# A change to a kernel

A Trainium2 kernel in Tile. Each change is traced through the code before it is run; then its result is given, and at the end why.

## The inputs

From the reference program:

~~~python
D_MODEL = 1024
BATCH = 1
SEQ = 256
DEPTH = 2
CTX_LEN = 256
GRID_W = 64
N_MOD = 9
EPS = 1e-6
FFN_RESIDUAL = 0.5
D_FF = 2816
HEAD_DIM = 64
ROPE_PAIRS = HEAD_DIM // 4
ROPE_THETA = 10000.0
BLOCK = 128
A_HEADS = 8
A_KV = 2
WINDOW = 128
B_HEADS = 8
B_KV = 2
C_HEADS = 4
C_HEAD_DIM = 128
C_CONV = 5
MLSTM_CHUNK = 64
F_BIAS_LO = 3.0
F_BIAS_HI = 6.0
A_WIDTH = A_HEADS * HEAD_DIM
A_KV_WIDTH = A_KV * HEAD_DIM
B_WIDTH = B_HEADS * HEAD_DIM
B_KV_WIDTH = B_KV * HEAD_DIM
C_WIDTH = C_HEADS * C_HEAD_DIM
BRANCH_WIDTH = 512
N_BRANCH = 3
IN_SIZES = (A_WIDTH, A_KV_WIDTH, A_KV_WIDTH, B_WIDTH, B_KV_WIDTH, B_KV_WIDTH, C_WIDTH, C_WIDTH, C_WIDTH, C_WIDTH, 4 * C_HEADS, N_BRANCH * D_MODEL)
IN_WIDTH = sum(IN_SIZES)
kernel_name = 'hybrid_diffusion_trunk'
_drawn_inputs = setup_inputs
def setup_inputs(seed: int = 0) -> dict:
    key = jax.random.key(seed)
    ks = jax.random.split(key, 20)
    f32 = jnp.float32
    def nrm(k, shape, scale):
        return jax.random.normal(k, shape, f32) * scale
    L = DEPTH
    i_bias = nrm(ks[15], (L, 2, C_HEADS), 0.1)
    f_bias = jnp.linspace(F_BIAS_LO, F_BIAS_HI, C_HEADS, dtype=f32) + nrm(ks[16], (L, 2, C_HEADS), 0.1)
    return {
        'x': nrm(ks[0], (BATCH, SEQ, D_MODEL), 1.0),
        'c': nrm(ks[1], (BATCH, D_MODEL), 1.0),
        'ctx': nrm(ks[2], (BATCH, CTX_LEN, D_MODEL), 1.0),
        'c_ctx': nrm(ks[3], (D_MODEL,), 1.0),
        'w_ada': nrm(ks[4], (L, D_MODEL, N_MOD * D_MODEL), 0.5 * D_MODEL ** -0.5),
        'b_ada': nrm(ks[5], (L, N_MOD * D_MODEL), 0.01),
        'norm_g': 1.0 + nrm(ks[6], (L, 6, D_MODEL), 0.02),
        'ffn_w_gate': nrm(ks[7], (L, 2, D_MODEL, D_FF), D_MODEL ** -0.5),
        'ffn_w_up': nrm(ks[8], (L, 2, D_MODEL, D_FF), D_MODEL ** -0.5),
        'ffn_w_down': nrm(ks[9], (L, 2, D_FF, D_MODEL), D_FF ** -0.5),
        'w_in': nrm(ks[10], (L, D_MODEL, IN_WIDTH), D_MODEL ** -0.5),
        'attn_sink': nrm(ks[11], (L, A_HEADS), 0.5),
        'qk_norm_g': 1.0 + nrm(ks[12], (L, 2, HEAD_DIM), 0.02),
        'conv_w': nrm(ks[13], (L, C_CONV, 2 * C_WIDTH), C_CONV ** -0.5),
        'conv_b': nrm(ks[14], (L, 2 * C_WIDTH), 0.01),
        'mlstm_gate_b': jnp.stack([i_bias, f_bias], axis=2).reshape(L, 4 * C_HEADS),
        'mlstm_norm_g': 1.0 + nrm(ks[17], (L, C_WIDTH), 0.02),
        'w_branch': nrm(ks[18], (L, N_BRANCH, BRANCH_WIDTH, D_MODEL), BRANCH_WIDTH ** -0.5),
        'w_out': nrm(ks[19], (L, D_MODEL, D_MODEL), D_MODEL ** -0.5),
    }
def setup_inputs(seed=0):
    import zlib
    import numpy as np
    out = dict(_drawn_inputs(seed))
    spreads = {}
    factors = {'norm_g': 3.604,
     'attn_sink': 8.0,
     'qk_norm_g': 8.0,
     'conv_b': 50.845,
     'mlstm_norm_g': 7.449}
    for name, (base, spread) in spreads.items():
        noise = np.random.default_rng([zlib.crc32(name.encode()), seed]).standard_normal(out[name].shape)
        drawn = base * np.exp(spread * noise) if base else spread * noise
        out[name] = __import__('jax').numpy.asarray(drawn.astype(out[name].dtype))
    for name, factor in factors.items():
        out[name] = (out[name] * factor).astype(out[name].dtype)
    return out
~~~

## The kernel

This version passes the check below. Parts that the changes do not touch are left out, as marked.

~~~python
import math
from contextlib import ExitStack, nullcontext
import numpy as np
import concourse.bass as bass
import concourse.tile as tile
from concourse import mybir
from concourse._compat import with_exitstack
F32 = mybir.dt.float32
F32R = mybir.dt.float32r
BF16 = mybir.dt.bfloat16
I32 = mybir.dt.int32
AF = mybir.ActivationFunctionType
ALU = mybir.AluOpType
AX = mybir.AxisListType
P = 128
# ... lines 16 to 26 left out
C_QA, C_KA, C_VA, C_QB, C_KB, C_VB, C_QM, C_KM, C_VM, C_OM, C_GM, C_GL = (
# ... lines 28 to 32 left out
PAIRS = [(i, j) for i in range(4) for j in range(i + 1)]
PAIR_IX = {p: n for n, p in enumerate(PAIRS)}
N_SLOT = 13
SLOT = 2064
URGENT = 400
N_RAW = 4
N_HI = 5
LA_DMA = 3
N_T512 = 8
ATT_LAG = 2
TURN = 2
# ... lines 44 to 51 stand in the diff
LA_CVT = 2
LA_END = 1
PRE = 4
HELD = 2
class Builder:
    def __init__(self, ctx, tc, a):
        self.tc, self.nc, self.a = tc, tc.nc, a
        pool = lambda name, bufs, **kw: ctx.enter_context(tc.tile_pool(name=name, bufs=bufs, **kw))
# ... lines 60 to 65 left out
        self.pp = pool("psum", 8, space=bass.MemoryType.PSUM)
# ... lines 67 to 73 left out
    def psum(self):
        return self.pp.tile([P, 512], F32, tag="ps", name=self.nm("ps"))
    def slot(self, shape, dt=F32):
        return self.sp.tile(shape, dt, tag="slot", name=self.nm("slot"))
# ... lines 78 to 87 left out
    def unit_src(self, key):
# ... lines 89 to 108 left out
        if kind == "fm":
            _, l, j = key
            return a["w_fm"][l, j], (NK, P), True
        if kind == "br":
            _, l, n, jp = key
            return a["w_br"][l, n, jp], (4, 256), True
        if kind == "out":
            _, l, n, ks = key
            src = a["w_out"][l, ks[0] * P:(ks[-1] + 1) * P, n * 512:(n + 1) * 512]
# ... lines 118 to 123 stand in the diff
        src, shape, split = self.unit_src(key)
        n = int(np.prod(shape))
        if key[0] == "ada0":
            raw = self.slot([P, *shape])
            for q in range(2):
                self.nc.sync.dma_start(raw[:, q], src[:, q])
            return raw, shape, split
# ... lines 131 to 145 left out
    def run_tasks(self, tasks):
        keys = [k for t in tasks for k in t[0]]
        raws, ready = {}, {}
        nd = ncv = pos = 0
        for ks, fn, *rest in tasks:
            use = pos + len(ks)
            want = min(len(keys), use + (rest[0] if rest else LA_CVT))
            while ncv < want:
                while nd <= ncv:
                    raws[nd] = self.dma_unit(keys[nd])
                    nd += 1
                ready[ncv] = self.cvt_unit(raws.pop(ncv))
                ncv += 1
            while nd < min(len(keys), ncv + LA_DMA):
                raws[nd] = self.dma_unit(keys[nd])
                nd += 1
            fn([ready.pop(i) for i in range(pos, use)])
# ... lines 163 to 177 left out
    def rsqrt(self, ss, n, scale):
# ... lines 179 to 181 left out
        v.tensor_scalar(out=x, in0=ss, scalar1=-0.5 * scale, scalar2=-0.5 * EPS, op0=ALU.mult, op1=ALU.add)
        v.tensor_scalar(out=y.bitcast(I32), in0=x.bitcast(I32), scalar1=-0.5, scalar2=RSQRT_SEED,
                        op0=ALU.mult, op1=ALU.add)
        for _ in range(3):
# ... lines 186 to 190 left out
            v.scalar_tensor_tensor(out=y, in0=t, scalar=1.5, in1=y, op0=ALU.add, op1=ALU.mult)
        return y
    def consts(self):
        nc, a, cp = self.nc, self.a, self.cp
        def load(name, shape, src):
            t = cp.tile(shape, F32, name=name)
            nc.scalar.dma_start(t, src)
            return t
        self.sc = load("sc", [P, NK, 32], a["cT"])
# ... lines 200 to 205 stand in the diff
        self.load_x(0, nc.scalar)
        self.ada_consts(0)
    def load_x(self, s, eng):
        eng.dma_start(self.X[s], self.a[("x", "ctx")[s]].rearrange("(b p) d -> p b d", p=P))
    def more_consts(self):
        nc, a, cp = self.nc, self.a, self.cp
        def load(name, shape, src):
# ... lines 213 to 223 left out
        nc.vector.tensor_copy(self.identr, self.ident)
# ... lines 225 to 228 left out
    def load_layer(self, name, shape, src, bufs=1):
# ... lines 230 to 232 left out
    def ada_consts(self, l):
        lp = self.lp
        self.L[l] = dict(
# ... lines 236 to 239 left out
            G=[self.dp.tile([2, D], F32, name=f"gate{l}{k}") for k in range(3)])
# ... lines 241 to 265 left out
    def ada_first(self, h):
        nc, v = self.nc, self.nc.vector
        st = {}
        def mk(k):
            def fn(units):
                if k == 0:
                    st["ps"] = self.psum()
                ps = st["ps"]
                for q in range(2):
                    for m in range(2):
                        r = 64 * q + 32 * m
                        nc.tensor.matmul(ps[r:r + 32, :], self.sc[:, k + q, :], units[0][:, q, m, :],
                                         start=(k == 0), stop=(k == NK - 2), skip_group_check=True)
                if k < NK - 2:
                    return
                src = self.ada_turn(self.ada_row(ps)).rearrange("p (i q m r) -> p q m i r", i=4, q=2, m=2)
                M = self.L[0]
                halves = lambda t: t[:, 0:4].rearrange("p (m h) i -> p h m i", h=2)[:, h]
                for s in range(2):
                    o = halves(M["modT"][:, :, :, s])
                    v.tensor_tensor(out=o, in0=src[:, 0, :, :, s], in1=halves(M["bT"]), op=ALU.add)
                    v.tensor_tensor(out=o, in0=src[:, 1, :, :, s], in1=o, op=ALU.add)
                    v.scalar_tensor_tensor(out=M["A"][:, 0, 4 * h:4 * h + 4, s], in0=M["modT"][:, 2 + h, :, s], scalar=1.0,
                                           in1=M["ngT"][:, 0, 4 * h:4 * h + 4], op0=ALU.add, op1=ALU.mult)
            return fn
        return [([("ada0", h, k)], mk(k), 0 if h else LA_CVT) for k in range(0, NK, 2)]
    def ada_tasks(self, l, ms):
        nc, v = self.nc, self.nc.vector
        out, due = [], []
        def block(m):
            st = {}
            def product(k):
                def fn(units):
# ... lines 299 to 302 left out
                    for s in range(2):
                        c, acc = self.sc[:, k, s:s + 1], st["acc"][s]
                        if k == 0:
                            v.tensor_scalar(out=acc, in0=units[0], scalar1=c, scalar2=None, op0=ALU.mult)
                        else:
                            v.scalar_tensor_tensor(out=acc, in0=units[0], scalar=c, in1=acc, op0=ALU.mult, op1=ALU.add)
                return fn
            def reduce(_):
                ps = st["ps"] = self.psum()
# ... lines 312 to 325 left out
        for m in ms:
            products, ends = block(m)
            for k, fn in enumerate(products):
                out.append(([("ada", l, m, k)], fn))
                if k in (1, PUT) and due:
                    out.append(([], due.pop(0)))
            due = ends
        return out + [([], fn) for fn in due]
    def ada_row(self, ps):
        row = self.t512()
        self.copy(row, ps)
        return row
    def ada_turn(self, row):
        pt = self.psum()
        for i in range(4):
            self.nc.tensor.transpose(pt[:, i * P:(i + 1) * P], row[:, i * P:(i + 1) * P], self.ident)
        return pt
    def ada_put(self, l, m, src):
# ... lines 344 to 346 left out
        v.tensor_tensor(out=M["modT"][:, sl], in0=src, in1=M["bT"][:, sl, :].unsqueeze(3).to_broadcast([P, 2, 4, 2]),
                        op=ALU.add)
        if m % 3 == 1:
# ... lines 350 to 352 left out
            for s in range(2):
                v.scalar_tensor_tensor(out=A[:, :, :, s], in0=M["modT"][:, sl, :, s], scalar=1.0,
                                       in1=ng, op0=ALU.add, op1=ALU.mult)
    def ada_gate(self, l, k, ps):
        nc, v = self.nc, self.nc.vector
        row, b, g = (self.t512() for _ in range(3))
        half = lambda x, j: x[j * 512:(j + 1) * 512].partition_broadcast(1)
        for j in range(2):
            for s in range(2):
# ... lines 362 to 365 left out
                v.tensor_tensor(out=o, in0=ps[r:r + 1, :], in1=b[r:r + 1, :], op=ALU.add)
# ... lines 367 to 369 left out
    def gate_task(self, l, k, streams):
        def fn(_):
            G = self.slot([P, 2, D])
# ... lines 373 to 376 left out
    def prenorm_stat(self, tbs, st):
# ... lines 378 to 384 left out
        for q, tb in enumerate(tbs):
# ... lines 386 to 390 left out
    def prenorm(self, l, k, s, st, c2s=range(4)):
        nc = self.nc
        M = self.L[l]
        if "hi" not in st:
            st["hi"] = [self.slot([P, 4, T], F32R) for _ in range(2)]
            st["lo"] = [self.slot([P, 4, T], F32R) for _ in range(2)]
        xn = [st["xn"][2 * s + b] for b in range(2)]
        for c2 in c2s:
            pt = self.psum()
            for ci in range(2):
                c = 2 * c2 + ci
                for b in range(2):
                    o = ci * 256 + b * P
                    nc.tensor.transpose(pt[:, o:o + P], xn[b][:, c * P:(c + 1) * P], self.ident)
            h = self.t512()
            for ci in range(2):
# ... lines 407 to 410 left out
                if ci == 0 and (s == 0 or c2 % 2):
                    nc.vector.tensor_scalar(out=o, in0=p, scalar1=sc, scalar2=sh, op0=ALU.mult, op1=ALU.add)
# ... lines 413 to 419 left out
    def y_half(self, st, tb, n):
        s = tb // 2
        Y = st.setdefault("Y", {})
        if s not in Y:
            Y[s] = self.slot([P, 2, D])
        return Y[s][:, tb % 2, n * 512:(n + 1) * 512]
    def post_evac(self, st, ps, tb, n, add):
        y = self.y_half(st, tb, n)
        if add:
            self.nc.vector.tensor_tensor(out=y, in0=ps, in1=y, op=ALU.add)
        else:
            self.copy(y, ps)
    def post(self, st, ps, tbs, n, add):
        for tb in tbs:
            self.post_evac(st, ps[tb], tb, n, add)
    def closing(self, st, streams, add, keys, mm, done, turn):
        ds = {}
        ga, gb = ([0, 1], [2, 3]) if len(streams) > 1 else ([0], [1])
        def post(tbs, n, last):
            with self.urgent():
                if add:
                    for tb in tbs:
                        self.post_evac(st, ds[tb, n], tb, n, add)
                self.post_half(st, tbs, n, last, None if add else ds)
# ... lines 444 to 446 left out
        def run(tbs, n, i, u):
            for tb in tbs:
                if (tb, n) not in ds:
                    ds[tb, n] = self.psum()
                mm(ds[tb, n], tb, i, u)
        def one(tbs, i):
            def fn(units):
                if i == nu - TURN and tbs is gb and len(streams) > 1:
                    turn()
                run(tbs, 0, i, units[0])
                if i == nu - 1:
                    post(tbs, 0, tbs is gb)
                    if tbs is gb and len(streams) == 1:
                        turn()
            return ([keys[0][i]], fn)
        def both(units):
            for g in (ga, gb):
                for i, u in enumerate(units):
                    run(g, 1, i, u)
                post(g, 1, g is ga)
        nu = len(keys[0])
        out = [one(ga, i) for i in range(nu)] + [(keys[1], both)]
        la = lambda i: [max(LA_END, min(LA_CVT, nu - 1 - i))] if len(streams) == 1 else []
        return out + [(*one(gb, i), *la(i)) for i in range(nu)]
    def urgent(self, yes=True):
        return self.tc.high_priority(offset=URGENT) if yes else nullcontext()
    def post_half(self, st, tbs, n, last, ds):
# ... lines 474 to 477 left out
        src = [ds[tb, n] if ds else self.y_half(st, tb, n) for tb in tbs]
        for q in range(len(tbs)):
            nc.scalar.activation(out=self.t512(), in_=src[q], func=AF.Square, accum_out=st[key][:, n, q:q + 1])
        for q, tb in enumerate(tbs):
            nc.vector.tensor_tensor(out=self.y_half(st, tb, n), in0=src[q], in1=self.Gt[tb // 2][:, n * 512:(n + 1) * 512],
                                    op=ALU.mult)
    def post_finish(self, st, tbs):
# ... lines 485 to 489 left out
        for q, tb in enumerate(tbs):
            x = self.X[tb // 2][:, tb % 2, :]
            v.scalar_tensor_tensor(out=x, in0=st["Y"][tb // 2][:, tb % 2, :], scalar=r[:, q:q + 1], in1=x,
                                   op0=ALU.mult, op1=ALU.add)
    def ffn_tasks(self, l, i, k, streams, st, pre, done, turn, halves=None, rest=None):
        nc = self.nc
        W = 256 * len(streams)
# ... lines 497 to 499 left out
        for part, nf in enumerate(FF_PARTS):
            hs = {}
            final = part == len(FF_PARTS) - 1
            def open_hidden(hs):
                if "hi" not in hs:
                    hs["hi"] = [self.slot([P, 4, W], F32R) for _ in range(2)]
                    hs["lo"] = [self.slot([P, 4, W], F32R) for _ in range(2)]
# ... lines 507 to 510 left out
            def act(hs, f, w, ps):
                if w == 0:
                    hs["sg"] = self.t512()
                    nc.scalar.activation(out=hs["sg"][:, :W], in_=ps[:, :W], func=AF.Silu)
                    return
                hid = hs.pop("sg")
                nc.vector.tensor_tensor(out=hid[:, :W], in0=ps[:, :W], in1=hid[:, :W], op=ALU.mult)
                self.split(hs["hi"][f // 4][:, f % 4, :], hs["lo"][f // 4][:, f % 4, :], hid[:, :W])
            def gu(f, w, hs=hs):
                def fn(units):
                    open_hidden(hs)
                    ps = self.psum()
                    mms(ps, units[0], 0, W)
                    act(hs, f, w, ps)
                return fn
            def early(units, hs=hs):
                open_hidden(hs)
                pss = [self.psum() for _ in units]
                for s in streams:
                    if s:
                        pre(s)
                    for n, u in enumerate(units):
                        mms(pss[n], u, 256 * s, 256 * s + 256)
                for n in range(len(units)):
                    act(hs, n // 2, n % 2, pss[n])
            def early_half(h, s, n, hs=hs):
                def fn(units):
                    if s == n == h == 0:
                        open_hidden(hs)
                        hs["early"] = []
                    if n == 0:
                        pre(s, range(2 * h, 2 * h + 2))
                    if s == h == 0:
                        hs["early"].append((units[0], self.psum()))
                    u, ps = hs["early"][n]
# ... lines 546 to 549 left out
            first = 0
            if part == 0 and len(streams) > 1:
                first = FIRST if halves else N_HI
                keys = [("gu", l, i, q // 2, q % 2) for q in range(first)]
                if halves:
                    out += [([keys[n]], early_half(0, 0, n)) for n in range(first)]
                    out.insert(AT, ([], rest))
                    out += weave([([], early_half(0, 1, n), 0) for n in range(first)], halves)
                    out += [([], early_half(1, s, n), 0) for s in range(2) for n in range(first)]
                else:
                    out.append((keys, early))
            for q in range(first, 2 * nf):
# ... lines 562 to 565 left out
            if final:
                keys = [[("down", l, i, n, tuple(f0 + f for f in fs)) for fs in groups] for n in range(2)]
                def mm(ps, tb, ui, u, hs=hs, groups=groups, nf=nf):
                    o = (tb - tbs[0]) * P
                    for x, f in enumerate(groups[ui]):
                        lh, ll = hs["hi"][f // 4][:, f % 4, o:o + P], hs["lo"][f // 4][:, f % 4, o:o + P]
                        self.mm3(ps, lh, ll, u[0][:, x, :], u[1][:, x, :], f == 0, f == nf - 1)
                out += self.closing(st, streams, part > 0, keys, mm, done, turn)
                continue
            for n in range(2):
                ds = {}
                def down(fs, part=part, nf=nf, n=n, hs=hs, ds=ds):
                    def fn(units):
                        u = units[0]
                        if fs[0] == 0:
                            ds["ps"] = {tb: self.psum() for tb in tbs}
                        for tb in tbs:
                            o = (tb - tbs[0]) * P
                            for x, f in enumerate(fs):
# ... lines 585 to 593 left out
    def tok_tasks(self, l, name, n, kper, tbs, ms, evac):
        ds = {}
        out = []
        ngroups = NK // kper
        def mk(gi):
            ks = tuple(range(gi * kper, (gi + 1) * kper))
            def fn(units, only=None, later=None):
                u = units[0]
                for tb in only or tbs:
                    if gi == 0:
                        ds[tb] = self.psum()
                    for x, k in enumerate(ks):
                        lh = ms["hi"][k // 4][:, k % 4, tb * P:(tb + 1) * P]
                        ll = ms["lo"][k // 4][:, k % 4, tb * P:(tb + 1) * P]
                        self.mm3(ds[tb][:, :n], lh, ll, u[0][:, x, :], u[1][:, x, :], k == 0, k == NK - 1)
                    if gi == ngroups - 1:
                        if later is None:
                            evac(tb, ds[tb][:, :n])
                        else:
                            later.append((evac, tb, ds[tb][:, :n]))
            return ([("tok", l, name, ks, n)], fn)
        return [mk(g) for g in range(ngroups)]
    def by_stream(self, tasks, pre):
        def fn(units):
            later = []
            for u, (_, t) in zip(units, tasks):
                t([u], [0, 1], later)
            pre(1)
            for evac, tb, ps in later:
                evac(tb, ps)
            for u, (_, t) in zip(units, tasks):
                t([u], [2, 3])
        return [([k for ks, _ in tasks for k in ks], fn)]
    def rope(self, dst, src, nh, tb, cos, sin, out=None):
# ... lines 628 to 637 left out
        v.tensor_tensor(out=dst if out is None else out, in0=dst, in1=t, op=ALU.add)
    def q_rows(self, q, src, tb, branch, ss):
# ... lines 640 to 649 left out
        nc.vector.tensor_reduce(out=ss, in_=sq.rearrange("p (h d) -> p h d", d=64), axis=AX.X, op=ALU.add)
# ... lines 651 to 659 left out
    def q_cols(self, Q, q, tb):
        nc = self.nc
        pt = self.psum()
        for c in range(4):
            nc.tensor.transpose(pt[:, c * P:(c + 1) * P], q[:, c * P:(c + 1) * P], self.ident)
# ... lines 665 to 670 left out
    def k_rows(self, R):
# ... lines 672 to 677 left out
        nc.vector.tensor_reduce(out=ss[:, :8], in_=sq.rearrange("p b (h d) -> p (b h) d", d=64), axis=AX.X, op=ALU.add)
# ... lines 679 to 692 left out
    def k_cols(self, R):
        nc = self.nc
        k = R.pop("krows")
        R["K"] = []
        for x in range(2):
            K = self.slot([P, 4, T], F32R)
            pt = self.psum()
            for tb in range(4):
                nc.tensor.transpose(pt[:, tb * P:(tb + 1) * P], k[:, tb, x, :], self.ident)
# ... lines 702 to 708 left out
    def mixer_tasks(self, l, need_ctx, ms, pre, done, turn):
        nc = self.nc
        st = {}
        qs = [0, 1] if need_ctx else [0]
        qtb = [2 * s + b for s in qs for b in range(2)]
        W = 256 * len(qs)
        out = [([], lambda _: self.mixer_consts(l))]
        R = {}
# ... lines 717 to 720 left out
        def vv(tb, ps):
            if "gm" not in R:
                R["gm"] = self.lp.tile([P, 4, 16], F32, tag="gm", name=self.nm("gm"))
                R["V"] = self.slot([P, 4, 4, P], F32R)
# ... lines 725 to 727 left out
        def qq(x):
            def f(tb, ps):
                if f"qr{x}" not in R:
                    R[f"qr{x}"] = self.slot([P, 4, T])
# ... lines 732 to 735 left out
        def qcols(x):
            def fn(_):
                R[f"q{x}"] = [self.slot([P, 4, T], F32R) for _ in range(2)]
                if x == 1:
                    n = 8 * len(qtb)
                    r = self.rsqrt(R["qss"].rearrange("p b h -> p (b h)")[:, :n], n, 1.0 / 64)
                    R["qsc"] = self.lp.tile([P, 2, 32], F32, tag="qsc", name=self.nm("qsc"))
                    for q, f in enumerate((ATT_SCALE, -ATT_SCALE)):
                        nc.vector.tensor_scalar(out=R["qsc"][:, q, :n], in0=r, scalar1=f, scalar2=None, op0=ALU.mult)
                for tb in qtb:
                    self.q_cols(R[f"q{x}"], R[f"qr{x}"][:, tb, :], tb)
                R.pop(f"qr{x}")
            return [([], fn)]
        def spill(_):
            for s in qs:
                nc.sync.dma_start(self.spill[s], self.X[s])
            self.X = [None, None]
        def unspill(_):
            for s in qs:
                self.X[s] = self.slot([P, 2, D])
                nc.sync.dma_start(self.X[s], self.spill[s])
        def vm(tb, ps):
            if "vm" not in R:
                R["vm"] = self.slot([P, 4, 4, 129])
                nc.vector.memset(R["vm"][:, :, :, 128:129], 1.0)
            self.copy(R["vm"][:, tb, :, 0:128], ps.rearrange("p (h d) -> p h d", h=4))
        def om(tb, ps):
            g = self.t512()
            nc.scalar.activation(out=g, in_=ps, func=AF.Sigmoid)
            R.setdefault("yr", {})[tb] = self.mlstm_readout(R, tb, g)
        def put_y2(_):
            for tb in qtb:
                self.put_y(R, tb, R["yr"].pop(tb))
        one = lambda f: [([], lambda _: f(R))]
        vt = self.tok_tasks(l, "vvg", 272, 2, range(4), ms, vv)
# ... lines 771 to 777 stand in the diff
        vm_ = self.tok_tasks(l, "vm", 512, 2, range(4), ms, vm)
        if need_ctx:
            out += self.by_stream(qa + vt[:1], pre)
        else:
# ... lines 782 to 799 stand in the diff
        keys = [[("out", l, n, ks) for ks in groups] for n in range(2)]
        def mm(ps, tb, ui, u):
            for x, k in enumerate(groups[ui]):
                lh = R["uhi"][k // 4][:, k % 4, tb * P:(tb + 1) * P]
                ll = R["ulo"][k // 4][:, k % 4, tb * P:(tb + 1) * P]
                self.mm3(ps, lh, ll, u[0][:, x, :], u[1][:, x, :], k == 0, k == NK - 1)
        return out + self.closing(st, qs, False, keys, mm, done, turn)
    def conv_task(self, l, c, ms, R, need_ctx):
        nc = self.nc
        W = 512 if (need_ctx or c >= 4) else 256
        def fn(units):
            u = units[0]
            if f"cv{c // 4}" not in R:
                R[f"cv{c // 4}"] = self.slot([P, 4, T])
            ps = self.psum()
            for k in range(NK):
                self.mm3(ps[:, :W], u[0][:, k, :], u[1][:, k, :], ms["hi"][k // 4][:, k % 4, :W],
                         ms["lo"][k // 4][:, k % 4, :W], k == 0, k == NK - 1)
            o = R[f"cv{c // 4}"][:, c % 4, :W].rearrange("p (s t) -> p s t", t=256)
            x = ps[:, :W].rearrange("p (s t) -> p s t", t=256)
            nc.scalar.activation(out=o, in_=x, func=AF.Identity, scale=self.convw[:, c, 2:3], bias=self.convb[:, c:c + 1])
            for d in (-2, -1, 1, 2):
                a, b = max(0, -d), 256 - max(0, d)
                nc.vector.scalar_tensor_tensor(out=o[:, :, a:b], in0=x[:, :, a + d:b + d], scalar=self.convw[:, c, 2 + d:3 + d],
                                               in1=o[:, :, a:b], op0=ALU.mult, op1=ALU.add)
        return ([("fm", l, c)], fn)
    def silu_task(self, R, need_ctx):
        nc = self.nc
        def fn(_):
            for g in range(2):
                W = 512 if (need_ctx or g == 1) else 256
                for h in range(2):
                    t = R[f"cv{g}"][:, 2 * h:2 * h + 2, :W]
                    nc.scalar.activation(out=t, in_=t, func=AF.Silu)
        return [([], fn)]
    def put_y(self, R, tb, y):
        nc = self.nc
        if "yh2" not in R:
            R["yh2"] = self.slot([P, 4, T], F32R)
            R["yl2"] = self.slot([P, 4, T], F32R)
        pt = self.psum()
        for c in range(4):
            nc.tensor.transpose(pt[:, c * P:(c + 1) * P], y[:, c * P:(c + 1) * P], self.ident)
# ... lines 843 to 847 left out
    def attn_steps(self, qtb, R):
        nc, v = self.nc, self.nc.vector
        items = [(x, tb, s, p) for x in range(2) for tb in qtb for s in range(2) for p in range(2)]
        blk, E, ET = {}, {}, {}
        def score(i):
# ... lines 853 to 865 left out
            for e in range(2):
                c = 2 * p + e
                ps = self.psum()
# ... lines 869 to 889 left out
            if x == 0:
                t = self.small()[:, :2]
                v.tensor_tensor(out=t, in0=self.sink[:, two], in1=nm[:, two], op=ALU.add)
                nc.scalar.activation(out=t, in_=t, func=AF.Exp)
                v.tensor_tensor(out=sm[:, two], in0=sm[:, two], in1=t, op=ALU.add)
# ... lines 895 to 900 left out
        def trans(i):
# ... lines 902 to 904 left out
            e = E.pop(i)
            for j in range(nkb // 2):
                pt = self.psum()
                for n in range(4):
                    kb = 2 * j + n // 2
                    nc.tensor.transpose(pt[:, n * P:(n + 1) * P], e[n % 2][:, kb * P:(kb + 1) * P], self.ident)
# ... lines 911 to 913 left out
        def pv(i):
            x, tb, s, p = items[i]
            nkb = 4 if tb < 2 else 2
            if p == 0:
                blk[x, tb]["O"] = self.psum()
            O = blk[x, tb]["O"]
            hi, lo = ET.pop(i)
# ... lines 921 to 929 left out
            if f"y{x}" not in R:
                R[f"y{x}"] = self.slot([P, 4, T])
# ... lines 932 to 934 left out
            for e in range(2):
                v.tensor_tensor(out=R[f"y{x}"][64 * e:64 * e + 64, 2 * s:2 * s + 2, tb * P:(tb + 1) * P],
                                in0=c4(O[0:64, :])[:, :, e, :], in1=c4(t[0:64, :])[:, :, e, :], op=ALU.add)
        n = len(items)
        steps = []
        def mk(i):
            def fn(_):
                if i < n:
                    score(i)
                if 0 <= i - ATT_LAG < n:
                    trans(i - ATT_LAG)
                if 0 <= i - ATT_LAG - 1 < n:
                    pv(i - ATT_LAG - 1)
            return ([], fn)
        for i in range(n + ATT_LAG + 1):
            steps.append(mk(i))
        return steps
    def mgate_steps(self, R):
        nc, v = self.nc, self.nc.vector
        def logsig(_):
            g = self.small3([P, 4, 16], "gat")
            v.tensor_tensor(out=g, in0=R["gm"], in1=self.gateb.unsqueeze(1).to_broadcast([P, 4, 16]), op=ALU.add)
# ... lines 957 to 960 left out
            v.tensor_scalar(out=s, in0=e, scalar1=2.0, scalar2=None, op0=ALU.add)
# ... lines 962 to 965 left out
            for q in (15, 13, 11, 9, 7, 5, 3):
                v.scalar_tensor_tensor(out=pl, in0=pl, scalar=1.0 / q, in1=z, op0=ALU.add, op1=ALU.mult)
            v.scalar_tensor_tensor(out=pl, in0=pl, scalar=1.0, in1=s, op0=ALU.add, op1=ALU.mult)
            v.tensor_scalar(out=pl, in0=pl, scalar1=2.0, scalar2=None, op0=ALU.mult)
            v.scalar_tensor_tensor(out=pl, in0=f, scalar=0.0, in1=pl, op0=ALU.min, op1=ALU.subtract)
            gz = self.small3([P, 4, 4, 8], "gz")
            v.memset(gz, 0.0)
            for dr in range(2):
                v.tensor_copy(gz[:, :, dr, 4 * dr:4 * dr + 4], g[:, :, 4 * dr:4 * dr + 4])
                v.tensor_copy(gz[:, :, 2 + dr, 4 * dr:4 * dr + 4], pl[:, :, 4 * dr:4 * dr + 4])
# ... lines 976 to 982 stand in the diff
                    o = ps[:8, b * P:(b + 1) * P]
# ... lines 984 to 997 stand in the diff
                o = KR[:, 4 + PAIR_IX[i, j], :]
# ... lines 999 to 1015 stand in the diff
            v.tensor_copy(ZN[:, :, 0:4], Z[:, :, 0:4])
            v.tensor_copy(ZN[:, :, 4:8], ps2[:, :144].rearrange("p (q r) -> p q r", r=8)[:, :, 4:8])
            em = self.lp.tile([P, 4, 8], F32, tag="em", name=self.nm("em"))
            nc.scalar.activation(out=em, in_=ZN[:, 14:18, :], func=AF.Exp, scale=-1.0)
            R["ZN"], R["em"] = ZN, em
            pt = self.psum()
            nc.tensor.transpose(pt[:32, :P], ZN[:, 0:4, :].rearrange("p b r -> p (b r)"), self.ident)
# ... lines 1023 to 1029 stand in the diff
        nc, v = self.nc, self.nc.vector
        def load(_):
            R["qb"] = []
            src = self.qrow.rearrange("(b d h) t -> h b d t", b=4, d=2)
            for g in range(2):
                R["qb"].append(self.slot([P, 2, 4, 2, P]))
                for h in range(2):
                    nc.scalar.dma_start(R["qb"][g][:, h], src[2 * g + h].partition_broadcast(P))
        items = [(s, h) for h in range(4) for s in qs]
# ... lines 1039 to 1042 left out
        def scores(i):
# ... lines 1044 to 1048 left out
            for n, j in enumerate(js):
                if n % 2 == 0:
                    C["S"].append(self.psum())
                nc.tensor.matmul(C["S"][n // 2][:, (n % 2) * 256:(n % 2) * 256 + 256], R["cv1"][:, h, j * P:(j + 1) * P],
                                 R["cv0"][:, h, s * 256:s * 256 + 256], start=True, stop=True)
            C["W"] = []
            for dr in range(2):
                pairs = [(b, j) for b in range(2) for j in jset(dr, 2 * s + b)]
                Wt = self.t1024([P, len(pairs), P])
                for n, (b, j) in enumerate(pairs):
                    tb = 2 * s + b
                    src = R["qb"][h // 2][:, h % 2, BLK[dr][tb], dr, :]
                    if j == tb:
                        v.tensor_tensor(out=Wt[:, n, :], in0=src, in1=self.maskr[:, 2 * dr, :].bitcast(F32), op=ALU.add)
                        src = Wt[:, n, :]
                    px = 4 + PAIR_IX[BLK[dr][tb], BLK[dr][j]]
# ... lines 1065 to 1070 left out
                C["W"].append((pairs, Wt))
        def nums(i):
            s, h = items[i]
            C = ctxs.pop(i)
            for b in range(2):
                tb = 2 * s + b
                ps = self.psum()
                for dr in range(2):
                    pairs, Wt = C["W"][dr]
                    mine = [(n, j) for n, (bb, j) in enumerate(pairs) if bb == b]
                    for q, (n, j) in enumerate(mine):
# ... lines 1082 to 1093 left out
                v.scalar_tensor_tensor(out=hm, in0=ps[:, 129:129 + P], scalar=r[:, 1:2], in1=hm, op0=ALU.mult, op1=ALU.add)
        n = len(items)
        def mk(i):
            def fn(_):
                if i < n:
                    scores(i)
                if i >= 1:
                    nums(i - 1)
            return ([], fn)
        return [([], load)] + [mk(i) for i in range(n + 1)]
    def mlstm_readout(self, R, tb, gate):
# ... lines 1105 to 1109 left out
        v.tensor_reduce(out=ss[:, :4], in_=junk, axis=AX.X, op=ALU.add)
        r = self.rsqrt(ss[:, :4], 4, 1.0 / P)
        for h in range(4):
            sl = slice(h * P, (h + 1) * P)
            v.scalar_tensor_tensor(out=y[:, sl], in0=hm[:, h, :], scalar=r[:, h:h + 1], in1=gate[:, sl],
                                   op0=ALU.mult, op1=ALU.mult)
        return y
    def split_y(self, R, n, W):
        def fn(_):
            y = R.pop(f"y{n}")
            R[f"yh{n}"] = self.slot([P, 4, T], F32R)
            R[f"yl{n}"] = self.slot([P, 4, T], F32R)
            for h in range(2):
# ... lines 1123 to 1129 stand in the diff
        def gate(u):
            pg = self.psum()
            for k in range(NK):
                self.mm3(pg[:, :W], u[0][:, k, :], u[1][:, k, :], ms["hi"][k // 4][:, k % 4, :W],
                         ms["lo"][k // 4][:, k % 4, :W], k == 0, k == NK - 1)
            return pg[:, :W]
        def ahead(j):
            def fn(units):
                if j % 2 == 0:
                    st["pre"] = self.wp.tile([P, 2 * W], F32, tag="raw", name=self.nm("pre"), bufs=N_RAW)
# ... lines 1140 to 1145 stand in the diff
                st[j] = gate(units[0])
            return ([("fm", l, 8 + 8 * n + j)], fn)
        def mk(j):
            def fn(units):
                if n == 0 and j == 0:
                    R["u"] = [self.slot([P, 4, W]) for _ in range(2)]
                if n == 2 and j % 4 == 0:
# ... lines 1153 to 1160 stand in the diff
                    pg = st["g"][:, j % 2, :]
                g = self.t512()[:, :W]
                nc.scalar.activation(out=g, in_=pg, func=AF.Sigmoid)
                if j % 2 == 0:
                    st["br"] = units.pop(0)
                bu = st["br"]
                pz = self.psum()
                c0 = (j % 2) * P
                for k in range(4):
                    self.mm3(pz[:, :W], bu[0][:, k, c0:c0 + P], bu[1][:, k, c0:c0 + P], R[f"yh{n}"][:, k, :W],
                             R[f"yl{n}"][:, k, :W], k == 0, k == 3)
                u = R["u"][j // 4][:, j % 4, :]
                if n == 0:
                    v.tensor_tensor(out=u, in0=pz[:, :W], in1=g, op=ALU.mult)
                else:
                    v.tensor_tensor(out=g, in0=pz[:, :W], in1=g, op=ALU.mult)
# ... lines 1177 to 1191 stand in the diff
    for i, t in enumerate(a[head:head + n]):
        out.append(t)
        want = (i + 1) * len(b) // n
        out += b[q:want]
        q = want
    return out + a[head + n:]
@with_exitstack
def kernel_body(ctx: ExitStack, tc: tile.TileContext, a: dict, out: bass.AP):
    B = Builder(ctx, tc, a)
# ... lines 1201 to 1206 left out
    def pre(n):
# ... lines 1208 to 1216 left out
    def turn(n):
        return (lambda: pre(n + 1)(0)) if n < 5 else (lambda: None)
    B.consts()
    first = B.ada_first(0), B.ada_first(1)
# ... lines 1221 to 1224 left out
    tasks = first[0][:1] + [([], lambda _: stat(0))] + first[0][1:AX_]
    tasks += [([], lambda _: B.load_x(1, nc.sync))] + first[0][AX_:]
    for n, (kind, l, k) in enumerate(subs):
        if kind == "mix":
            tasks += B.mixer_tasks(l, l == 0, states[n], pre(n), done(n), turn(n))
            continue
        sub = B.ffn_tasks(l, k // 2, k, streams(n), states[n], pre(n), done(n), turn(n), first[1] if n == 0 else None, rest)
        head = 4 if n else 4 + 1 + 3 * FIRST + len(first[1])
        side = []
        if k == 0:
            side = B.ada_tasks(l, range(2, 9))
        elif l == 0:
            side = B.ada_tasks(1, range(2))
        tasks += weave(sub, side, head, 12)
    B.run_tasks(tasks)
_OUT_SHAPE = (256, 1024)
def _layout(inp):
# ... lines 1242 to 1260 left out
    qcols = np.concatenate([np.arange(h * 64, h * 64 + 64) for h in order])
    a["w_qa"] = c(w[:, :, C_QA + qcols])
    a["w_qb"] = c(w[:, :, C_QB + qcols])
# ... lines 1264 to 1268 left out
    fm = np.concatenate([w[:, :, C_QM:C_QM + 1024], w[:, :, C_GL:C_GL + 3072]], axis=2)
    a["w_fm"] = c(fm.reshape(2, NK, P, 32, P).transpose(0, 3, 2, 1, 4))
# ... lines 1271 to 1278 left out
    a["ident"] = np.eye(P, dtype=np.float32)
# ... lines 1280 to 1307 left out
~~~

## The check

Each version is built for the chip and then run in the instruction-level simulator with its race detector on. The run must end, and the outputs must be finite and agree with the reference within bounds. A version can fail by a data race, a semaphore race, a deadlock, NaN or inf, wrong values, a read of memory that it has not written, or a refusal by the build. The simulator fills memory that was never written with NaN and refuses most reads of bytes that still belong to an earlier tile. Tile gives a tile its slot at its first write; tiles of one tag take their slots in the order in which the code first writes them, while other ready work may be reordered; a deadlock over slots is found when the kernel is built.

## Change 1, to the kernel above

~~~diff
--- before.py
+++ after.py
@@ -44,8 +44,6 @@
 FIRST = 5
 AT = 3
 QC = 1
-VA, VB = 1, 2
-VL = 1, 1, 2
 PUT = 5
 AX_ = 3
 QB = 4
@@ -118,6 +116,7 @@
             return src.rearrange("(k p) c -> p k c", p=P), (len(ks), 512), True
         if kind == "pre":
             _, n, jp, w = key
+            self.stored.remove((n, jp))
             return self.pre[n][jp][:, :2 * w].rearrange("p (a b) -> p a b", a=2), (2, w), False
         raise KeyError(key)
     def dma_unit(self, key):
@@ -200,6 +199,7 @@
         self.ident = load("ident", [P, P], a["ident"])
         self.X = [self.slot([P, 2, D]) for s in range(2)]
         self.qrow = self.dp.tile([32, P], F32, name="qrow")
+        self.stored = set()
         self.pre = [self.dp.tile([4, P, 2 * T], F32, name=f"pre{n}") for n in range(2)]
         self.spill = [self.dp.tile([P, 2, D], F32, name=f"spill{s}") for s in range(2)]
         nc.scalar.activation(out=self.sc, in_=self.sc, func=AF.Silu)
@@ -771,7 +771,7 @@
         qa = self.tok_tasks(l, "qa", 512, 2, qtb, ms, qq(0))
         qb = self.tok_tasks(l, "qb", 512, 2, qtb, ms, qq(1))
         conv = [self.conv_task(l, c, ms, R, need_ctx) for c in range(8)]
-        pre_, mrg = zip(*[self.merge_tasks(l, n, ms, R, qs) for n in range(3)])
+        pre_, mrg = zip(*[self.merge_tasks(l, n, ms, R, qs, m) for n, m in enumerate((8, 8 if need_ctx else PRE, HELD))])
         att = self.attn_steps(qtb, R)
         gates = self.mgate_steps(R)
         kk_ = self.tok_tasks(l, "kk", 256, 4, range(4), ms, kk)
@@ -782,18 +782,22 @@
             out += qa + qb[:QB] + [([], lambda _: pre(1))] + vt[:1]
             qb = qb[QB:]
         out += kk_ + [([], spill)] + one(self.k_rows) + vt[1:]
-        nv, va, vb = (0, VA, VB) if need_ctx else VL
-        out += vm_[:nv] + one(self.k_cols) + qcols(0) + qb[:QC]
+        out += vm_[:0 if need_ctx else 1] + one(self.k_cols) + qcols(0) + qb[:QC]
         qb = qb[QC:]
-        side = gates[:1] + qb[:1] + gates[1:2] + qb[1:] + vm_[nv:va] + gates[2:] + vm_[va:vb] + qcols(1) + vm_[vb:]
+        if need_ctx:
+            side = [t for p in zip(gates, qb) for t in p] + gates[3:4] + vm_[:1] + gates[4:] + vm_[1:2] + qcols(1) + vm_[2:]
+            side, with_conv, with_mem = weave(side, pre_[0]), pre_[1][:PRE], pre_[1][PRE:]
+        else:
+            side = [t for p in zip(gates, vm_[1:]) for t in p] + gates[3:4] + qcols(1) + gates[4:]
+            side, with_conv, with_mem = weave(side, pre_[0][:PRE]), pre_[0][PRE:], pre_[1]
         na = 4 * len(qtb)
-        out += weave(att[:na], weave(side, pre_[0])) + weave(att[na:], weave(conv, pre_[1][:PRE]))
+        out += weave(att[:na], side) + weave(att[na:], weave(conv, with_conv))
         out += self.silu_task(R, need_ctx)
         mem = self.mlstm_steps(R, qs)
-        out += mem[:1] + self.split_y(R, 0, W) + weave(weave(mrg[0], pre_[1][PRE:]), mem[1:])
+        out += mem[:1] + self.split_y(R, 0, W) + weave(weave(with_mem, mrg[0]), mem[1:])
         out += self.split_y(R, 1, W)
-        out += weave(self.tok_tasks(l, "om", 512, 2, qtb, ms, om), mrg[1][:2])
-        out += mrg[1][2:] + pre_[2] + [([], put_y2)]
+        out += weave(mrg[1][:PRE], self.tok_tasks(l, "om", 512, 2, qtb, ms, om))
+        out += mrg[1][PRE:6] + pre_[2][:1] + mrg[1][6:7] + [([], put_y2)] + mrg[1][7:] + pre_[2][1:]
         out += mrg[2]
         out += self.gate_task(l, 1, qs) + [([], unspill)]
         groups = [(2 * g, 2 * g + 1) for g in range(4)]
@@ -976,7 +980,8 @@
             R["gz"] = gz
         def rows(_):
             gz = R["gz"]
-            RW = self.slot([8, 4, 512])
+            R["RK"] = self.slot([P, SLOT])
+            RW = R["RK"][0:8, :2048].rearrange("p (q t) -> p q t", q=4)
             for q in range(2):
                 ps = self.psum()
                 for b in range(4):
@@ -984,14 +989,20 @@
                     nc.tensor.matmul(o, gz[:, SEQ_TB[0][b], 2 * q, :], self.ident, start=True, stop=False)
                     nc.tensor.matmul(o, gz[:, SEQ_TB[1][b], 2 * q + 1, :], self.anti, start=False, stop=True)
                 v.tensor_copy(RW[:, q, :], ps[:8, :])
-            b_r, m_r = RW[:, 2, :], RW[:, 3, :]
-            i_r, f_r = RW[:, 0, :], RW[:, 1, :]
+        def parts():
+            RK = R["RK"]
+            RW = RK[0:8, :2048].rearrange("p (q t) -> p q t", q=4)
+            return RK[32:40, :1792].rearrange("p (q t) -> p q t", q=14), RK[32:40, 1792:1796], [RW[:, q, :] for q in range(4)]
+        def scans(_):
+            _, _, (i_r, f_r, b_r, m_r) = parts()
             for b in range(4):
                 sl = slice(b * P, (b + 1) * P)
                 v.tensor_tensor_scan(out=b_r[:, sl], data0=self.ones[:8].to_broadcast([8, P]), data1=f_r[:, sl],
                                      initial=0.0, op0=ALU.mult, op1=ALU.add)
             v.tensor_tensor_scan(out=m_r, data0=f_r, data1=i_r, initial=0.0, op0=ALU.add, op1=ALU.max)
-            KR = self.slot([8, 14, P])
+        def decays(_):
+            KR, ends, (i_r, f_r, b_r, m_r) = parts()
+            v.tensor_copy(ends, b_r.rearrange("p (b t) -> p b t", b=4)[:, :, P - 1])
             v.tensor_tensor(out=KR[:, 0:4, :], in0=b_r.rearrange("p (b t) -> p b t", b=4),
                             in1=m_r.rearrange("p (b t) -> p b t", b=4), op=ALU.subtract)
             for (i, j) in PAIRS:
@@ -999,17 +1010,18 @@
                 if i == j:
                     v.tensor_tensor(out=o, in0=i_r[:, i * P:(i + 1) * P], in1=b_r[:, i * P:(i + 1) * P], op=ALU.subtract)
                 else:
-                    v.tensor_scalar(out=o, in0=KR[:, 4 + PAIR_IX[i - 1, j], :], scalar1=b_r[:, i * P - 1:i * P],
+                    v.tensor_scalar(out=o, in0=KR[:, 4 + PAIR_IX[i - 1, j], :], scalar1=ends[:, i - 1:i],
                                     scalar2=None, op0=ALU.add)
-            R["KR"], R["m_r"] = KR, m_r
         def cols(_):
-            KR, m_r = R.pop("KR"), R.pop("m_r")
-            ps = self.psum()
-            for q in range(18):
-                src = KR[:, q, :] if q < 14 else m_r[:, (q - 14) * P:(q - 13) * P]
-                nc.tensor.transpose(ps[:, q * 8:(q + 1) * 8], src, self.ident[:8, :8])
+            KR, _, (_, _, _, m_r) = parts()
+            R.pop("RK")
             Z = self.lp.tile([P, 18, 8], F32, tag="Z", name=self.nm("Z"))
-            v.tensor_copy(Z, ps[:, :144].rearrange("p (q r) -> p q r", r=8))
+            for r, qs in ((32, range(14)), (0, range(14, 18))):
+                ps = self.psum()
+                for n, q in enumerate(qs):
+                    src = KR[:, q, :] if r else m_r[:, n * P:(n + 1) * P]
+                    nc.tensor.transpose(ps[:, n * 8:(n + 1) * 8], src, self.ident[r:r + 8, r:r + 8])
+                v.tensor_copy(Z[:, qs[0]:qs[-1] + 1, :], ps[:, :8 * len(qs)].rearrange("p (q r) -> p q r", r=8))
             ps2 = self.psum()
             nc.tensor.matmul(ps2[:, :144], self.anti, Z.rearrange("p q r -> p (q r)"), start=True, stop=True)
             ZN = self.lp.tile([P, 18, 8], F32, tag="ZN", name=self.nm("ZN"))
@@ -1023,7 +1035,7 @@
             rows_ = self.t512([32, P])
             v.tensor_copy(rows_, pt[:32, :P])
             nc.scalar.dma_start(self.qrow, rows_)
-        return [([], logsig), ([], rows), ([], cols)]
+        return [([], logsig), ([], rows), ([], scans), ([], decays), ([], cols)]
     def small3(self, shape, tag):
         return self.lp.tile(shape, F32, tag="s3" + tag, name=self.nm("s3"))
     def mlstm_steps(self, R, qs):
@@ -1123,7 +1135,7 @@
                 sl = (slice(None), slice(2 * h, 2 * h + 2), slice(0, W))
                 self.split(R[f"yh{n}"][sl], R[f"yl{n}"][sl], y[sl])
         return [([], fn)]
-    def merge_tasks(self, l, n, ms, R, qs):
+    def merge_tasks(self, l, n, ms, R, qs, early):
         nc, v = self.nc, self.nc.vector
         W = 256 * len(qs)
         st = {}
@@ -1140,6 +1152,7 @@
                 nc.scalar.activation(out=st["pre"][:, (j % 2) * W:(j % 2) * W + W], in_=gate(units[0]), func=AF.Copy)
                 if j % 2:
                     nc.scalar.dma_start(self.pre[n][j // 2][:, :2 * W], st.pop("pre"))
+                    self.stored.add((n, j // 2))
             return ([("fm", l, 8 + 8 * n + j)], fn)
         def held(j):
             def fn(units):
@@ -1153,8 +1166,10 @@
                     R.setdefault("uhi", []).append(self.slot([P, 4, W], F32R))
                     R.setdefault("ulo", []).append(self.slot([P, 4, W], F32R))
                 units = list(units)
-                if n == 2:
-                    pg = gate(units.pop(0)) if j >= HELD else st.pop(j)
+                if j >= early:
+                    pg = gate(units.pop(0))
+                elif n == 2:
+                    pg = st.pop(j)
                 else:
                     if j % 2 == 0:
                         st["g"] = units.pop(0).rearrange("p (a b) -> p a b", a=2)
@@ -1177,15 +1192,14 @@
                     v.tensor_tensor(out=u, in0=u, in1=g, op=ALU.add)
                 if n == 2:
                     self.split(R["uhi"][j // 4][:, j % 4, :], R["ulo"][j // 4][:, j % 4, :], u)
-            if n == 2:
-                keys = [("fm", l, 8 + 8 * n + j)] if j >= HELD else []
+            if j >= early:
+                keys = [("fm", l, 8 + 8 * n + j)]
             else:
-                keys = [("pre", n, j // 2, W)] if j % 2 == 0 else []
+                keys = [("pre", n, j // 2, W)] if n < 2 and j % 2 == 0 else []
             if j % 2 == 0:
                 keys.append(("br", l, n, j // 2))
             return (keys, fn)
-        first = [held(j) for j in range(HELD)] if n == 2 else [ahead(j) for j in range(8)]
-        return first, [mk(j) for j in range(8)]
+        return [(held if n == 2 else ahead)(j) for j in range(early)], [mk(j) for j in range(8)]
 def weave(a, b, head=0, tail=0):
     n = len(a) - head - tail
     out, q = list(a[:head]), 0
~~~

### Trace

1. Hunks in order.
 - `VA, VB, VL` are deleted.
 - `unit_src` gains `self.stored.remove((n, jp))`, and `consts` creates the Python set.
 - The mixer hunk passes `early` = 8, 8, 2 (layer 0) or 8, 4, 2 (layer 1) and reorders gates, `vm`, `qcols(1)`, aheads, `om`, `mrg[1]` and `put_y2`.
 - The gate hunk replaces `RW` and `KR` (two "slot" tiles) by one `RK` [128, 2064], with partitions 0-7 and 32-39 in use, and splits `rows` into rows, scans and decays.
 - `cols` uses two "ps" tiles instead of one for its 18 transposes.
 - `merge_tasks` selects keys and the gate source by `j >= early`.

2. Names. The only printed use of `VL` and `VA, VB` was `nv, va, vb = ...`, which is replaced. `qs` in `cols` is the loop's own local. `parts()` runs before `R.pop("RK")`, and the views it returned stay in use. The gate list now has five entries, and both `side` forms use all five.

3. RK layout. RW takes columns 0..2047 of partitions 0-7. KR takes 14*128 = 1792 columns on partitions 32-39, and `ends` takes 1792..1795 there. 2064 floats equals the size of `vm` [4,4,129], so the tag's slot does not grow. Do the views overlap? Their partitions are disjoint, and `ends` starts where KR stops.

4. Written before read? `rows` writes q 0 and 1. `scans` writes b_r in four 128-column pieces and m_r over 512 columns. `decays` copies columns 127, 255, 383 and 511 of b_r to `ends`. For i=1 the old scalar was b_r column 127 and the new one is `ends[:, 0:1]`; for i=3 it was column 383 and is now `ends[:, 2:3]`. PAIRS visits i in ascending order, so (i-1, j) exists already. Values are unchanged.

5. Operand quadrants. `tensor_tensor` reads b_r with m_r, or i_r with b_r, all from partition 0, and writes at 32. The Trainium skill's Vector engine page warns about two SBUF inputs in different quadrants, and here both inputs start in one. The `tensor_scalar` reads KR at 32 with scalar `ends` at 32; that is what the copy provides. No pair is mixed.

6. Transposes. KR at partitions 32-39 pairs with `self.ident[32:40, 32:40]`, an 8x8 identity on the same row group; m_r pairs with `[0:8, 0:8]`. Could two row tiles write one bank? The PSUM page makes that a collision. `ps = self.psum()` stands inside the outer loop, so q 0-13 (112 columns) and q 14-17 (32 columns) have separate banks. `Z[:, 0:14]` and `Z[:, 14:18]` cover all 18 rows before the `anti` matmul.

7. Task coverage. In layer 0, qb has 3 tasks left after QC; zip gives g0,qb1,g1,qb2,g2,qb3, then g3,vm0,g4,vm1,qcols,vm2,vm3. In layer 1, vm0 goes first, then g0,vm1,g1,vm2,g2,vm3,g3,qcols,g4. Each product runs once and in k order. `qcols(1)` follows all qb groups and precedes `att[na:]`, where x=1 begins.

8. Merge units. For n=1, j=4 in layer 1 the keys are [fm, br]: `gate(units.pop(0))`, then `st["br"] = units.pop(0)`. For j=5, [fm] alone. For j=0, [pre, br]; j=1 takes none and reads `st["g"]`. For n=2, j<2 `st.pop(j)` follows both held tasks. Orders agree.

9. Can `stored.remove` raise? A DMA is at most 5 keys past `use` (2 + LA_DMA). In layer 1 the order is ah0,m0,m1,ah1,m2,m3,ah2,m4,m5,ah3,m6,m7. Store (1,0) falls at ah1 and (1,1) at ah3. The keys after ah3's are pre03, br, pre10, br, om0, om1, pre11. Before ah3's body the first five are requested: pre10 is stored, and pre11 is the seventh, so not requested. The next keyed task, m6, reaches it after the add. For n=0, stores 0 and 1 fall in `side`, and 2 and 3 among the convs; the last ahead's window is ah0, pre00, br, ah1, pre01, which are stored. In layer 0, (1,3) is stored at ah7, with pre13 far beyond. All eight are removed there, so no stale entry masks layer 1. DRAM writes and reads go through the same Tile tiles `self.pre`.

10. Slots, layer 0 (13). ms 4, V, K 2, q0 2 = 9; y0 10; RK 11; qr1 12. `cols` frees RK, 11; q1 makes 13; qr1 goes, 12; vm 13. It fits.

11. Slots, layer 1. 9 + qr1 = 10, RK 11, y0 12, vm 13 at vm3. Then `qcols(1)` wants two while RK is still held, as g4 comes later; q0[0] has had its last read in score(5), so 12 are held: demand 14. Is that a cycle? Running the weave, attention step 6 is followed by qcols and step 7 by g4. RK is freed by `cols`; q0[1] and K[0] are freed by score(7), the last x=0 score. Neither reads q1, nor does either first-write a "slot" tile. In PSUM the two blocked q_cols transposes can hold two banks, O one, and vm's four are already evacuated, leaving five for cols and score(7). Other ready work may pass the blocked writes, so three slots come free. The next slot after q1 is cv0 or y1, behind q1 in order, and nothing above needs it. The body of `q_cols` is partly left out; its printed part shows no hold beyond `pt`. It is a stall, not a cycle.

12. PSUM holds. `om` keeps 4 banks (layer 0) while mrg[1] 0-3 take one `pz` each: 5 plus transients. Two held gates plus pg and pz come later. During attention vm's 4 plus O leave three for transients, as q0-3 groups did.

13. `put_y2` now precedes mrg[1] j=7: ms 4, u 2, yh1/yl1 2, yh2/yl2 2 = 10, with three spare for the remainder; hm's last readers are the readouts at om3. At mrg[2]: 4+2+2+4 = 12. u[1] at m4 comes after scores of heads 0 and 1 (both layers), so qb[0] is released.

14. "hi" units: at an odd j, the held br, the current fm and two ahead are 4 of 5. Raw tiles: `st["pre"]` spans m0 and m1 as it spanned m2 and m3 before; conversions that free raws wait on neither. The conversion body is left out.

15. Weighing. Values, partitions, banks and store-before-load all close. The riskiest access is q1's first write in layer 1 with 12 slots taken and two wanted; score(7) and `cols`, which need no q1, close it. The forecast is a pass, with a slot deadlock as the residual risk.

Verdict before the run: it passes the check (chance of passing: 79 in 100).

### Result

The version passed the check. It also gave the right result on a Trainium2 chip.

## Why change 1 passed

A near version failed with a data race:

~~~text
PsumBankConflict: PSUM bank conflict (core 0): PE WRITE(ps_792_4639) and the earlier PE WRITE(ps_792_4639) both use PSUM bank 6, partitions 0-31, and nothing orders them: the earlier instruction is PE instruction #2586 and engine PE is only synchronized with PE instructions through #2536. PSUM collision: two Tensor Engine matmuls from different row tiles (stationary operands at SBUF partitions 32 and 0, tiling mode 32x128) write the same PSUM bank quadrant (partitions 0-127 and 0-127) without ordering. The PE array runs different row tiles of one tiling mode concurrently; on trn2 this is NRT error 1004 (PSUM_COLLISION) at 4 or more fp32 columns per matmul and silently wrong sums at 1-2 colum [cut]
~~~

From that version to this one:

~~~diff
--- before.py
+++ after.py
@@ -117,4 +117,5 @@
         if kind == "pre":
             _, n, jp, w = key
+            self.stored.remove((n, jp))
             return self.pre[n][jp][:, :2 * w].rearrange("p (a b) -> p a b", a=2), (2, w), False
         raise KeyError(key)
@@ -199,4 +200,5 @@
         self.X = [self.slot([P, 2, D]) for s in range(2)]
         self.qrow = self.dp.tile([32, P], F32, name="qrow")
+        self.stored = set()
         self.pre = [self.dp.tile([4, P, 2 * T], F32, name=f"pre{n}") for n in range(2)]
         self.spill = [self.dp.tile([P, 2, D], F32, name=f"spill{s}") for s in range(2)]
@@ -793,5 +795,5 @@
         out += self.silu_task(R, need_ctx)
         mem = self.mlstm_steps(R, qs)
-        out += mem[:1] + self.split_y(R, 0, W) + weave(weave(mrg[0], with_mem), mem[1:])
+        out += mem[:1] + self.split_y(R, 0, W) + weave(weave(with_mem, mrg[0]), mem[1:])
         out += self.split_y(R, 1, W)
         out += weave(mrg[1][:PRE], self.tok_tasks(l, "om", 512, 2, qtb, ms, om))
@@ -1014,11 +1016,11 @@
             KR, _, (_, _, _, m_r) = parts()
             R.pop("RK")
-            ps = self.psum()
-            for q in range(18):
-                src = KR[:, q, :] if q < 14 else m_r[:, (q - 14) * P:(q - 13) * P]
-                r = 32 if q < 14 else 0
-                nc.tensor.transpose(ps[:, q * 8:(q + 1) * 8], src, self.ident[r:r + 8, r:r + 8])
             Z = self.lp.tile([P, 18, 8], F32, tag="Z", name=self.nm("Z"))
-            v.tensor_copy(Z, ps[:, :144].rearrange("p (q r) -> p q r", r=8))
+            for r, qs in ((32, range(14)), (0, range(14, 18))):
+                ps = self.psum()
+                for n, q in enumerate(qs):
+                    src = KR[:, q, :] if r else m_r[:, n * P:(n + 1) * P]
+                    nc.tensor.transpose(ps[:, n * 8:(n + 1) * 8], src, self.ident[r:r + 8, r:r + 8])
+                v.tensor_copy(Z[:, qs[0]:qs[-1] + 1, :], ps[:, :8 * len(qs)].rearrange("p (q r) -> p q r", r=8))
             ps2 = self.psum()
             nc.tensor.matmul(ps2[:, :144], self.anti, Z.rearrange("p q r -> p (q r)"), start=True, stop=True)
@@ -1151,4 +1153,5 @@
                 if j % 2:
                     nc.scalar.dma_start(self.pre[n][j // 2][:, :2 * W], st.pop("pre"))
+                    self.stored.add((n, j // 2))
             return ([("fm", l, 8 + 8 * n + j)], fn)
         def held(j):
~~~

The change puts KR on partitions 32-39 while m_r stays on 0-7, so `cols` transposes from two row tiles. 89-text

The near version sent all 18 transposes into one `ps`. Its message names `ps_792_4639`, bank 6, partitions 0-31, and stationary operands at partitions 32 and 0. The pair is likely across the q=13 to q=14 switch. Disjoint columns do not help. Here `for r, qs in ((32, range(14)), (0, range(14, 18)))` calls `self.psum()` once per row group. Columns 0-111 of one tile and 0-31 of another land in different banks, since two live tiles never share one, and `Z` collects rows 0-13 and 14-17.

A second place could have broken. With `weave(mrg[0], with_mem)`, layer 1's last ahead comes after m7. `run_tasks` requests five keys past `use` before the body runs: pre10, br, om0, om1, pre11. Pre11 would be loaded before its store, giving layer 0's stale data (not run). `weave(with_mem, mrg[0])` puts pre03 and its br in between, so pre11 is seventh, and `self.stored.remove` would raise during tracing if it came early.

The trace in hindsight. The forecast was right. Step 6 decided it: it raised the row-tile question and closed it with the `ps = self.psum()` inside the outer loop. Step 9 closed the other ordering risk, finding pre11 seventh past ah3 and outside the five-key window; the recount agrees. The pass settles step 11's doubt over a slot deadlock at `qcols(1)`, where 14 tiles are wanted of 13, and the slot sums of steps 10 and 13. Steps 11 and 14 rested in part on left-out lines, the body of `q_cols` and the conversion.

To carry over. When operands of transposes or matmuls move to another 32-partition group, check that row groups of one tiling mode write PSUM tiles of their own, since unordered writes to disjoint columns of one bank and quadrant still collide. When tasks are rewoven under a prefetch window, count the keys between each DRAM store and its load.
